# A change to a kernel

A Trainium2 kernel in raw Bass. Each change is traced through the code before it is run; then its result is given, and at the end why.

## The inputs

From the reference program:

~~~python
D_MODEL = 2048
BATCH = 1
SEQ = 256
DEPTH = 1
DEC_BATCH = 8
DEC_SEQ = 4
PAST_LEN = 2048
PAGE_SIZE = 128
GDN_HEADS = 8
GDN_DK = 128
GDN_DV = 128
GDN_CONV = 4
MLSTM_HEADS = 8
MLSTM_DK = 128
MLSTM_DV = 128
D_FF = 5632
FFN_CONV = 3
CHUNK = 64
EPS = 1e-6
GDN_QK = GDN_HEADS * GDN_DK
GDN_V = GDN_HEADS * GDN_DV
GDN_QKV = 2 * GDN_QK + GDN_V
ML_QK = MLSTM_HEADS * MLSTM_DK
ML_V = MLSTM_HEADS * MLSTM_DV
ML_QKV = 2 * ML_QK + ML_V
IN_SIZES = (GDN_QKV, GDN_V, GDN_HEADS, GDN_HEADS, ML_QKV, MLSTM_HEADS, MLSTM_HEADS, ML_V, D_MODEL, D_MODEL)
IN_COLS = sum(IN_SIZES)
kernel_name = 'hybrid_gdn_mlstm_convffn_step'
~~~

The reference program's inputs, by name, type and shape:

~~~text
x_prompt: float32 [1, 256, 2048]
x_sample: float32 [8, 4, 2048]
state_gdn_conv: float32 [1, 8, 3, 3072]
state_gdn_S: float32 [1, 8, 8, 128, 128]
state_ml_C: float32 [1, 8, 8, 128, 128]
state_ml_n: float32 [1, 8, 8, 128]
state_ml_m: float32 [1, 8, 8]
state_ffn_conv: float32 [1, 8, 2, 11264]
norm_mix_w: float32 [1, 2048]
w_in: float32 [1, 2048, 12320]
gdn_conv_w: float32 [1, 4, 3072]
gdn_A_log: float32 [1, 8]
gdn_dt_bias: float32 [1, 8]
gdn_norm_w: float32 [1, 128]
w_branch_a: float32 [1, 1024, 2048]
ml_b_i: float32 [1, 8]
ml_b_f: float32 [1, 8]
w_branch_b: float32 [1, 1024, 2048]
w_out: float32 [1, 2048, 2048]
norm_ffn_w: float32 [1, 2048]
w_up: float32 [1, 2048, 11264]
ffn_conv_w: float32 [1, 3, 11264]
w_down: float32 [1, 5632, 2048]
norm_final_w: float32 [2048]
~~~

## The kernel

This version passes the check below. Parts that the changes do not touch are left out, as marked.

~~~python
import concourse.bass as bass
from concourse import mybir
from concourse.alu_op_type import AluOpType as ALU
from contextlib import ExitStack
P = 128
F32 = mybir.dt.float32
F32R = mybir.dt.float32r
ACT = mybir.ActivationFunctionType
EPS = 1e-6
NEG = -1e30
SIG_MIN = -40.0
EXP_LN = "natural_log_exp_and_others"
# ... lines 13 to 19 left out
class Steps:
    def __init__(self, sem, names):
        self.sem, self.names, self.at = sem, names.split(), 0
        assert len(set(self.names)) == len(self.names)
    def done(self, name):
        assert self.names[self.at % len(self.names)] == name, (name, self.names[self.at % len(self.names)])
        self.at += 1
        return self.sem, 1
    def after(self, name, r=0):
        return self.sem, r * len(self.names) + self.names.index(name) + 1
    def before(self, r):
        return self.sem, r * len(self.names)
# ... lines 32 to 41 left out
def build(nc, a, o):
    D = a["w_in"].shape[1]
    KT = D // P
    TP = a["x_prompt"].shape[1]
    NB, L = a["x_sample"].shape[0], a["x_sample"].shape[1]
    TS = NB * L
    T = TP + TS
    CH = 128
    NCH = TP // CH
    H = a["state_gdn_S"].shape[2]
# ... lines 52 to 56 left out
    GW, FW = GPAD + TP + NB * GS, FPAD + TP + NB * FS
    GV, FV = GW - GPAD, FW - FPAD
# ... lines 59 to 67 left out
    QSCALE = float(P) ** -0.5
    PARTS = [(P, 0, 0), (P, P, 1), (TS, TP, 2)]
# ... lines 70 to 74 left out
    MR = 2 * T + TS + NB
# ... lines 76 to 83 left out
    m_scr = nc.dram_tensor("mlstm_rows", [H, MR], F32, kind="Internal").ap()
    q_gate, q_branch, q_out, q_ffn = 16, 24, 28, 32
# ... lines 86 to 92 stand in the diff
        end = nc.sbuf_usable_end
        top = (nc.sbuf_base + 31) // 32 * 32
        def size_of(shape):
# ... lines 96 to 99 left out
        class Region:
            def __init__(self, at, nbytes):
                self.at, self.end = at, at + nbytes
                assert self.end <= end, (self.end, end)
            def put(self, name, shape, dt=F32):
                n = size_of(shape)
                assert self.at + n <= self.end, (name, self.at + n - self.end)
                t = nc.alloc_sbuf_tensor_at(name, shape, dt, offset=self.at)
                self.at += n
                return t
# ... lines 110 to 112 left out
        b_gq = b_lo + 4 * 4 * P * 4
        n_gq = 37152
# ... lines 115 to 123 left out
        def tiles(name, at, n, dt=F32):
            return nc.alloc_sbuf_tensor_at(name, [P, n, T], dt, offset=at)
        zm = tiles("mqkvo", b_zm, 4 * H)
# ... lines 127 to 143 left out
        mx = Region(b_mx, end - b_mx)
        ident = mx.put("ident", [P, P])
        ones = mx.put("ones", [P, P])
        incl = mx.put("mask_chunk", [P, P])
# ... lines 148 to 153 stand in the diff
        wn = mx.put("norm_w", [P, 3, KT])
        wgn = mx.put("gdn_norm_w_t", [P, 1])
        eps = mx.put("eps_col", [P, 1])
# ... lines 157 to 165 left out
        s1 = Region(b_e, 2 * H * TB)
        g_row, m_row = s1.put("gdn_rows_sb", [H, 3, T]), s1.put("mlstm_rows_sb", [H, MR])
# ... lines 168 to 177 stand in the diff
        gq = [sx.put(f"gdn_qkv{i}", [P, 3, GW]) for i in range(2)]
        sg_at = sx.at
        sg = sx.put("sig", [P, 3 * GV + T])
        s6 = Region(sg_at, size_of([P, 3 * GV + T]))
        rn = s6.put("rn", [P, 2, T])
        sq = s6.put("sq", [P, 2, T])
        qkv = sx.put("qkv", [P, 3, T])
        grow = sx.put("gdn_rows_b", [P, 3, T])
        s2 = Region(sx.at, 4 * TB)
        dec, bd, nt0, psb = (sx.put(n, [P, T]) for n in ("decay", "beta_decay", "nt0", "p_sb"))
        cv = s2.put("conv_out", [P, 3 * GV])
# ... lines 189 to 204 stand in the diff
        ss = sy.put("S_sample", [P, NB, P])
        oldr = sy.put("gdn_old", [P, 3 * H, OLD])
        g_lrow = sy.put("gdn_last_rows", [NR, 3, P])
        s8 = Region(b_scr, n_scr)
        kw, vt = s8.put("kw", [P, 3, P]), s8.put("vt", [P, 3, P + 1])
# ... lines 210 to 215 stand in the diff
        ctn = s8.put("ct_n", [P, P + 1])
        cout = s8.put("C_prompt", [P, P])
# ... lines 218 to 224 stand in the diff
        u_out = s10.put("ffn_last_sel", [P, 8, FPAD * (1 + NB)])
        u_lrow = s10.put("ffn_last_rows", [FPAD * (1 + NB), 2, NG])
# ... lines 227 to 235 left out
        ps = ctx.enter_context(nc.psum_tensor("products", [P, 4, NG], F32))
        pm = ctx.enter_context(nc.psum_tensor("mixer", [P, 4, NG], F32))
        bo, bw, bu = pm[:, 3], ps[:, 2], ps[:, 3]
        def sem(name):
            return ctx.enter_context(nc.semaphore(name))
# ... lines 241 to 248 left out
        stored, ss_out, cs_out = sem("outputs_stored"), sem("S_stored"), sem("C_stored")
        lrow_out, y_out = sem("last_rows_stored"), sem("y_stored")
        st_a = Steps(sem("start_act"), "sq0 sq1 sq2 lnp lns expp exps " + " ".join(f"hi{f}" for f in range(KT)) + " smhi")
        st_d = Steps(sem("start_dve"), "xs0 xs1 xs2 cw nw ns old0 old1 old2 " + " ".join(f"lo{f}" for f in range(KT)) + " smlo")
# ... lines 253 to 280 stand in the diff
        vt_ones, uu_zero = sem("vt_ones_set"), sem("u_pads_zero")
        br_d = Steps(sem("branch_dve"), "s0 s1 lo0 lo1 s2 s3 lo2 lo3")
        ot_t = Steps(sem("out_pe"), "x0 x1 x2 x3")
# ... lines 284 to 304 left out
        def spaced(ap, step):
            return bass.AP(tensor=ap.tensor, offset=ap.offset, ap=list(ap.ap)[:-1] + [[step, NB], [1, L]])
        def one(t, i):
# ... lines 308 to 313 stand in the diff
            eng.nop(nofuse=True)
        def freed(g, m):
            return bank_free, 4 * g + (m + 5)
        def in_place(kind, i, m=3):
            return freed(QUAD_OF[kind, i], m)
# ... lines 319 to 331 left out
        def _(sp):
# ... lines 333 to 434 left out
        def _(pool):
            made = [0]
            def done(instruction):
                made[0] += 1
                instruction.then_inc(consts, 1)
                pool.wait_ge(consts, made[0])
            def keep(t, pattern, base, channel, fill=0.0, op=ALU.is_ge):
                done(pool.affine_select(out=t, in_=t, compare_op=op, fill=fill, base=base,
                                        pattern=pattern, channel_multiplier=channel))
# ... lines 444 to 459 left out
            for k in range(NLEV):
# ... lines 461 to 464 left out
                keep(half, [[-2 * s, P // (2 * s)], [0, s]], 0, 1)
                keep(half, [[2 * s, P // (2 * s)], [0, s]], s - 1, -1)
# ... lines 467 to 472 stand in the diff
                    pool.wait_ge(*prep_d.after("cv23", h - 2))
                    pool.wait_ge(*prep_a.after("c2", h - 2))
                    pool.wait_ge(*prep_p.after("lb", h - 2))
                old = oldr[:].rearrange("p (t h) n -> p h t n", h=H)[:, h]
# ... lines 477 to 483 stand in the diff
                    pool.wait_ge(*prep_t.after("last", h - 1))
                pool.tensor_copy(g_last[:, :, 0:GPAD], g[:, :, TP:TP + GPAD]).then_inc(*prep_p.done("la"))
# ... lines 486 to 492 left out
                pool.tensor_scalar(sg[:, 0:3 * GV], cv[:], SIG_MIN, None, ALU.max).then_inc(*prep_p.done("clamp"))
# ... lines 494 to 496 left out
                pool.tensor_tensor(z[:], z[:], sg[:, 3 * GV:], ALU.mult).then_inc(*prep_p.done("zz"))
# ... lines 498 to 500 left out
                pool.tensor_tensor(sq[:], qkv[:, 0:2], qkv[:, 0:2], ALU.mult).then_inc(*prep_p.done("sq"))
                pool.wait_ge(grow_in, 16 * (h + 1))
                if h >= 2:
                    pool.wait_ge(*scan_d.before(h - 1))
                    pool.wait_ge(*scan_p.before(h - 1))
# ... lines 506 to 513 stand in the diff
                pool.wait_ge(*scan_a.after("vn_s", h))
                if h:
                    pool.wait_ge(*scan_t.before(h))
                else:
# ... lines 518 to 525 stand in the diff
                pool.tensor_tensor(ss[:], ss[:], ec[:, NCH:].unsqueeze(2).to_broadcast([P, NB, P]), ALU.mult)\
                    .then_inc(*scan_p.done("sse"))
                yield 17
                pool.wait_ge(*scan_d.after("go", h))
# ... lines 530 to 540 stand in the diff
                                   ALU.mult).then_inc(*mp.done("cs"))
            pool.wait_ge(*st_d.after("old2"))
# ... lines 543 to 592 left out
        def _(act):
# ... lines 594 to 627 left out
            def gates_rows():
# ... lines 629 to 642 left out
                nc.scalar.activation(g_row[:, 2], sp_out[:, 1], ACT.Exp, scale=-1.0).then_inc(*gate_a.done("beta"))
                yield 12
# ... lines 645 to 650 stand in the diff
                yield 15
# ... lines 652 to 667 left out
            def evacuate(t):
                (kind, i), m = ORDER[t // 4], t % 4
                act.wait_ge(blocks, 4 * (t + 1))
                src = ps[:, t % 2, 0:T]
# ... lines 672 to 694 left out
                else:
# ... lines 696 to 698 left out
                    if m == 0 and i == 5:
                        for steps in (scan_d, scan_a, scan_p, scan_t):
                            act.wait_ge(*steps.before(H))
# ... lines 702 to 708 stand in the diff
                act.wait_ge(*old_p.before(h + 1))
                for steps in (prep_d, prep_p, prep_t):
                    act.wait_ge(*steps.before(h))
                for t in range(3):
                    nc.scalar.activation(cv[:, t * GV:(t + 1) * GV], g[:, t, 0:GV], ACT.Copy,
                                         scale=gcw[:, 0, t * H + h:t * H + h + 1]).then_inc(*prep_a.done(f"c{t}"))
# ... lines 715 to 739 left out
                act.wait_ge(*prep_a.after("rn1", h))
                nc.scalar.activation(rn[:], rn[:], ACT.Exp, scale=-0.5).then_inc(*prep_a.done("rn2"))
                yield 10
# ... lines 743 to 759 stand in the diff
                    if l == 1:
                        nc.scalar.activation(psb[0:TS, TP:T], pm[0:TS, 2, TP:T], ACT.Copy).then_inc(*prep_a.done("psb1s"))
                    nc.scalar.activation(psb[:, 0:TP], pm[:, 2, 0:TP], ACT.Copy).then_inc(*prep_a.done(f"psb{l}"))
# ... lines 763 to 765 left out
            def scan(h):
# ... lines 767 to 772 left out
                act.wait_ge(*scan_t.after("T1", h))
# ... lines 774 to 783 stand in the diff
                nc.scalar.activation(sqo[:], bo[:, 0:T], ACT.Square).then_inc(*scan_a.done("sqo"))
# ... lines 785 to 815 left out
            def mlstm(i):
                yield 0
                act.wait_ge(*md_.after("Ds", i))
                nc.scalar.activation(md[:, 0:TP + P], md[:, 0:TP + P], ACT.Exp).then_inc(*ma.done("d1"))
                nc.scalar.activation(md[0:TS, TP + P:], md[0:TS, TP + P:], ACT.Exp).then_inc(*ma.done("d2"))
# ... lines 821 to 832 stand in the diff
                    nc.scalar.activation(cts[:, 4 * half:4 * half + 4].rearrange("p b k -> p (b k)"), bank,
                                         ACT.Copy).then_inc(*ma.done(f"ct{half}"))
# ... lines 835 to 856 left out
                act.wait_ge(*md_.after("ho", i))
                nc.scalar.activation(one(mh_hi, i), mh[:], ACT.Copy).then_inc(*ma.done("hi"))
# ... lines 859 to 865 stand in the diff
                if slot and slot % 4 == 0:
# ... lines 867 to 896 left out
            with act.Fori(0, 4) as i:
# ... lines 898 to 901 left out
                def evacuate(m, done):
                    act.wait_ge(*freed(i + g_out, m))
                    nc.scalar.activation(one(f_hi, 4 * i + m), one(x2, 4 * i + m), ACT.Copy,
                                         scale=wn[:, 1, bass.ds(4 * i + m, 1)]).then_inc(*ot_a.done(f"hi{m}"))
# ... lines 906 to 913 left out
            for c, n in enumerate(CHUNKS):
                def up(i, tail_next):
                    r = i + g0
                    def tap(dst, m, name, offset):
                        act.wait_ge(*freed(2 * i + (g + (offset > 0)), m))
                        nc.scalar.activation(dst[:, m], uu[:, m, 0:FV], ACT.Copy,
                                             scale=fcw[:, 0, bass.ds(4 * r + (m + offset), 1)]).then_inc(*up_a.done(f"{name}{m}"))
# ... lines 921 to 970 left out
        def _(dve):
            tt, tc, ts, stt = nc.vector.tensor_tensor, nc.vector.tensor_copy, nc.vector.tensor_scalar, nc.vector.scalar_tensor_tensor
# ... lines 973 to 985 left out
            nc.vector.tensor_copy(n_s[:].rearrange("p b h -> p (b h)"), pm[:, 0, 256:256 + NB * H]).then_inc(*st_d.done("ns"))
# ... lines 987 to 998 left out
            def g(name, instruction):
                instruction.then_inc(*gate_d.done(name))
                step(gate_d, name)
# ... lines 1002 to 1009 left out
            def gates_rows():
# ... lines 1011 to 1043 left out
                g("gl2", tt(seqd(e_row[:]), seqd(G)[..., L - 1:].to_broadcast([H, NB, L]), seqd(G), ALU.subtract))
                yield 15
# ... lines 1046 to 1052 stand in the diff
                g("b1", tc(b_row[:, 0:CH], cum[1][:, 1, 0:CH]))
                g("b2", ts(b_row[:, CH:TP], cum[1][:, 1, CH:TP], cum[1][:, 1, CH - 1:CH], None, ALU.add))
# ... lines 1055 to 1061 left out
                cm_p, cm_s = cmx[0][:], cmx[1][:]
# ... lines 1063 to 1078 left out
                yield 26
                g("sw1", ts(cm_p[:, 0:TP], c_row[:, 0:TP], mxl[:, 0:1], None, ALU.subtract))
# ... lines 1081 to 1094 stand in the diff
                    if then:
                        step(prep_d, name, h)
# ... lines 1097 to 1113 left out
                cv3, sg3 = cv[:].rearrange("p (t g) -> p t g", t=3), sg[:, 0:3 * GV].rearrange("p (t g) -> p t g", t=3)
# ... lines 1115 to 1141 left out
                def part(t, n, cc):
# ... lines 1143 to 1172 left out
                yield 24
                dve.wait_ge(*prep_t.after("xx6", h))
# ... lines 1175 to 1181 stand in the diff
                dve.wait_ge(*scan_t.after("u0", h))
                dve.wait_ge(ss_out, 32 * h)
# ... lines 1184 to 1192 left out
                d("rs", stt(r_s[:], bw[0:TS, 3 * P:], nbeta[0:TS, 2, h:h + 1], bv[0:TS, 2], ALU.mult, ALU.add))
                yield 16
# ... lines 1195 to 1204 stand in the diff
                yield 19
                dve.wait_ge(*scan_a.after("hi", h))
# ... lines 1207 to 1214 left out
            def mlstm(i):
                def d(name, instruction):
                    instruction.then_inc(*md_.done(name))
# ... lines 1218 to 1256 left out
                dve.wait_ge(*ma.after("so3", i))
                d("ho", tt(mh[:], mh[:], so[:], ALU.mult))
# ... lines 1259 to 1267 stand in the diff
            front(dve, lambda slot: split_lo(0, slot + 3, 4),
                  [Lane(0, gates_rows())] + [Lane(PREP_AT[h], prepare(h)) for h in range(H)]
# ... lines 1270 to 1316 left out
            for c, n in enumerate(CHUNKS):
# ... lines 1318 to 1378 left out
                else:
                    for i in range(4):
                        at = 4 * n * i
# ... lines 1382 to 1389 left out
        def _(pe):
            mm = nc.tensor.matmul
            def turn(out, in_, n):
                return nc.tensor.transpose(out, in_, ident[0:n, 0:n])
# ... lines 1394 to 1414 left out
            def gates_rows():
                yield 2
                pe.wait_ge(*st_d.after("smlo"))
                for k in range(KT):
                    last = product(pm[:, 3, 0:T], sm_hi[:, k], sm_lo[:, k], h_hi[:, k], h_lo[:, k], k == 0, k == KT - 1)
# ... lines 1420 to 1439 stand in the diff
                pe.wait_ge(*prep_d.before(h))
                for t in range(3):
# ... lines 1442 to 1446 left out
                for t in range(2):
                    last = mm(pm[:, t, 0:T], ones[:], sq[:, t], start=True, stop=True)
                last.then_inc(*prep_t.done("norm"))
# ... lines 1450 to 1456 stand in the diff
                    pe.wait_ge(*gate_d.after("nbB"))
                for n, t0, c in PARTS:
                    cc = slice(t0, t0 + n)
# ... lines 1460 to 1466 stand in the diff
                last.then_inc(*prep_t.done("kq"))
                yield 12
                pe.wait_ge(*prep_d.after("xt2", h))
                for n, t0, c in PARTS:
# ... lines 1471 to 1483 stand in the diff
                        cc = slice(t0, t0 + n)
                        last = mm(pm[0:n, 2, cc], nt[0:n, cc], xx[0:n, 0, cc], start=True, stop=True)
# ... lines 1486 to 1488 left out
                    for n, t0, c in parts:
                        cc = slice(t0, t0 + n)
# ... lines 1491 to 1501 left out
                for c in range(NCH):
                    last = mm(pm[0:64, 1, 64 * c:64 * c + 64], psb[64:P, 64 * c:64 * c + 64], xx[64:P, 1, P * c + 64:P * c + P],
# ... lines 1504 to 1510 stand in the diff
                pe.wait_ge(*scan_d.before(h))
                pe.wait_ge(*scan_a.before(h))
# ... lines 1513 to 1524 left out
                mm(bw[:, 2 * P:3 * P], xx[:, 1, c1], rr[:], start=True, stop=True).then_inc(*scan_t.done("T1"))
                yield 6
# ... lines 1527 to 1533 stand in the diff
                mm(bo[:, c1], S[:], qe[:, c1], start=True, stop=False)
# ... lines 1535 to 1563 stand in the diff
                if i == 0:
# ... lines 1565 to 1575 stand in the diff
                mm(pm[0:TS, 2, TP + P:MS], k_t[:, TP:T], q_t[:, TP:T], start=True, stop=True).then_inc(*mt.done("kq"))
                yield 1
                pe.wait_ge(cs_in, 16 * (i + 1))
                for half, bank in enumerate((pm[:, 3], bw)):
                    for b in range(4):
                        last = turn(bank[:, b * P:(b + 1) * P], cs[i % 2][:, 4 * half + b], P)
# ... lines 1582 to 1588 stand in the diff
                    last = mm(pm[:, bank, P:TP], lhs[1], mpt[:, TP:TP + P], start=False, stop=True)
                last.then_inc(*mt.done("num"))
# ... lines 1591 to 1597 left out
                for b in range(NB):
                    cc = slice(b * L, b * L + L)
# ... lines 1600 to 1603 left out
                pe.wait_ge(*md_.after("ns2", i))
# ... lines 1605 to 1613 stand in the diff
                if j == 0:
                    pe.wait_ge(bank_free, t + 3)
                pe.wait_ge(lo_ready, slot + 1)
                for k in range(4):
                    kk = 4 * j + k
# ... lines 1619 to 1623 left out
            def column_tile(q, b0, n, bank, free, x_hi, x_lo, ring, mixer=None, stages=0, b_all=0, n_all=16, x_last=None):
                pe.wait_ge(bank_free, free)
                for j in range(n):
# ... lines 1627 to 1629 left out
                    hi, lo = ring_slot(whi, whi2, b0 + j, ring), ring_slot(wlo, wlo2, b0 + j, ring)
                    for k in range(4):
                        kk = 4 * j + k
# ... lines 1633 to 1648 left out
            with pe.Fori(0, 4) as i:
                for u in range(4):
                    x_hi, x_lo = ((go_hi, go_lo), (mh_hi, mh_lo))[u % 2]
                    pe.wait_ge(bank_free, 8 * i + (4 * g_branch + 2 * u + 2))
                    for j in range(4):
                        pe.wait_ge(lo_ready, 16 * (i + q_branch) + (4 * u + j + 1))
                        for k in range(4):
                            kk = 2 * j + k // 2
# ... lines 1657 to 1744 left out
~~~

## The check

Each version is built for the chip and then run in the instruction-level simulator with its race detector on. The run must end, and the outputs must be finite and agree with the reference within bounds. A version can fail by a data race, a semaphore race, a deadlock, NaN or inf, wrong values, a read of memory that it has not written, or a refusal by the build. The simulator fills memory that was never written with NaN and refuses most reads of bytes that still belong to an earlier tile. The race detector takes semaphore waits and drains, with what follows from them, as order. Queue order serves between TensorE's matmuls and transposes, except in the row-tile case below; on another engine it does not order a compute instruction's write after an earlier compute instruction's read, whatever the distance. It also counts as data races, when nothing orders them, two engines on one PSUM bank and 32-partition quadrant, reads included; two matmuls from different row tiles of one tiling mode into one bank and quadrant; and two Pool instructions in which different Q7 cores both read or both write the same 16 partitions, the cores being counted from each operand's start partition. A wait on an engine's compute instruction covers its earlier compute instructions. Most reads of SBUF or PSUM bytes last written under another tensor's name are refused, padding included.

## Change 1, to the kernel above

~~~diff
--- before.py
+++ after.py
@@ -86,7 +86,7 @@
     g_gate, g_branch, g_out, g_ffn = 16, 24, 32, 36
     assert len(ORDER) == q_branch
     CHUNKS = [4, 4, 3]
-    N_CONST = 5 + 4 * 2 - 1 + 4 * 6 + 3 + 1
+    N_CONST = 5 + 4 * 2 - 1 + 4 * 6 + 3 + 1 + 9 + 5
     N_STORED, N_GROW, N_LROW = 4, 2 * H, 2 * H + 4 * sum(CHUNKS)
     ctx = ExitStack()
     with ctx:
@@ -148,6 +148,7 @@
         incl_s = mx.put("mask_seq", [TS, TS])
         lev = mx.put("mask_level", [P, NLEV, P])
         seq = mx.put("seq_of", [TS, NB])
+        seq2, seq4 = mx.put("seq_of_pair", [P, 2]), mx.put("seq_of_four", [2 * TS, 4])
         gcw = mx.put("gdn_conv_w_t", [P, GC, 3 * H])
         cols = mx.put("token_cols", [P, 5, 3, H])
         nbeta = mx.put("minus_beta", [P, 3, H])
@@ -168,10 +169,11 @@
         sp_in, sp_out = s1.put("sp_in", [H, 3, T]), s1.put("sp_out", [H, 3, T])
         c_row, e_row = s1.put("c_row", [H, T]), s1.put("e_row", [H, T])
         b_row, mmx = s1.put("b_row", [H, T]), s1.put("m_max", [H, T])
-        s1b = Region(b_gq + n_gq - 4224, 4224)
+        s1b = Region(b_gq + n_gq - 1376, 1376)
         mxl, m_new, f_row = s1b.put("m_last", [H, 1 + NB]), s1b.put("m_new", [H, 1 + NB]), s1b.put("b_last", [H, 1 + NB])
         ig = s1b.put("ig", [H, T])
         s1c = Region(b_zm + 24 * TB, 8 * TB)
+        e4, sw4 = s1c.put("e_sample_4", [H, P]), s1c.put("sw_sample_4", [H, P])
         cum = [s1c.put(f"cum{i}", [H, 2, T]) for i in range(2)]
         cmx = [s1c.put(f"cum_max{i}", [H, T]) for i in range(2)]
         sx, sy = Region(b_gq, n_gq), Region(b_scr, n_scr)
@@ -189,16 +191,19 @@
         at_, nt1 = bd, dec
         handed = []
         for par, reg in enumerate((sx, sy)):
-            qe, ke, pt = (reg.put(f"{n}_{par}", [P, T]) for n in ("qe", "ke", "pt"))
+            kq = reg.put(f"ke_qe_{par}", [P, 2, T])
+            ke, qe, pt = kq[:, 0], kq[:, 1], reg.put(f"pt_{par}", [P, T])
             kg, bv = (reg.put(f"{n}_{par}", [P, 3, P]) for n in ("kg", "bv"))
             xx = reg.put(f"x_xt_{par}", [P, 2, T])
             ec = reg.put(f"eg_last_{par}", [P, NCH + NB])
-            handed.append((qe, ke, pt, kg, bv, xx, ec))
-        vnm = sx.put("v_new_by_seq", [TS, NB, P])
+            x4 = reg.put(f"xt_sample_{par}", [TS, P])
+            handed.append((x4, kq, qe, ke, pt, kg, bv, xx, ec))
+        vnm = sx.put("v_new_by_seq", [2 * TS, 4, P])
+        k4 = sx.put("k_sample_4", [P, P])
         zt = [sy.put(f"z{i}", [P, T]) for i in range(3)]
         S, rr = sy.put("S", [P, P]), sy.put("resid", [P, P])
         vn = [sy.put(f"v_new{i}", [P, P]) for i in range(2)]
-        ks_s, r_s, vn_s = sy.put("ks_sample", [P, TS]), sy.put("resid_s", [TS, P]), sy.put("v_new_s", [TS, P])
+        ks_s, r_s, vn_s = sy.put("ks_sample", [P, 2, TS]), sy.put("resid_s", [TS, P]), sy.put("v_new_s", [P, P])
         gout, rso = sy.put("gdn_out", [P, T]), sy.put("rs_o", [P, T])
         sqo = rso
         g_last = sy.put("gdn_last_cols", [P, 3, NR])
@@ -210,6 +215,7 @@
         md = s8.put("m_decay", [P, MS])
         mpt = md
         mrow = s8.put("mlstm_rows_b", [P, MR])
+        kv4 = s8.put("kv_sample_4", [P, 2, P])
         qw, prd = s8.put("qw", [P, TS]), s8.put("qw_n", [P, TS])
         so = s8.put("sig_o", [P, T])
         dn, mh = s8.put("den", [P, T]), s8.put("mh", [P, T])
@@ -218,7 +224,7 @@
         cs = [s8.put(f"C_sample{i}", [P, NB, P]) for i in range(2)]
         cts_at = s8.at
         cts = s8.put("Ct_sample", [P, NB, P])
-        km = nc.alloc_sbuf_tensor_at("kw_by_seq", [TS, NB, P], F32, offset=cts_at)
+        km = nc.alloc_sbuf_tensor_at("kw_by_seq", [P, 2, P], F32, offset=cts_at)
         s10 = Region(b_scr, n_scr)
         xg = s10.put("x_group", [P, 3, NG])
         st_rows = s10.put("ffn_old_rows", [NB * FPAD, 2, NG])
@@ -253,28 +259,28 @@
         st_t = Steps(sem("start_pe"), "consts old " + " ".join(f"x{f}" for f in range(KT)) + " small")
         LEVELS = range(1, NLEV)
         old_p = Steps(sem("gdn_old_pool"), "put")
-        prep_a = Steps(sem("prep_act"), "c0 c1 c2 lr sg1 sg2 sg3 d1 d2 rn1 rn2 kg0 kg1 kg2 x0a x0b psb1s "
+        prep_a = Steps(sem("prep_act"), "c0 c1 c2 lr sg1 sg2 sg3 d1 d2 rn1 rn2 kg0 kg1 x0a x0b kg2 psb1s "
                        + " ".join(f"psb{l}" for l in LEVELS) + " psb6")
         prep_d = Steps(sem("prep_dve"), " ".join(f"cv{t}{j}" for j in range(1, GC) for t in range(3))
                        + " clampz qkv1 qkv2 d0 d1 d2 bd1 bd2 k q ke qe bv0 bv1 bv2 at1 at2 n0a n0b xt1 xt2 pt1 pt2 n1a n1b xx1s "
                        + " ".join(f"xx{l} n{l + 1}" for l in LEVELS[:-1]) + " xx5 xx6")
-        prep_p = Steps(sem("prep_pool"), "la lb clamp zz sq ec1 ec2")
-        prep_t = Steps(sem("prep_pe"), "last norm tr kk kq x0 " + " ".join(f"p{l} xx{l}" for l in LEVELS) + " p6 xx6")
+        prep_p = Steps(sem("prep_pool"), "la lb clamp zz sq ec1 ec2 k4 x4")
+        prep_t = Steps(sem("prep_pe"), "last norm tr kk kq x0 trs " + " ".join(f"p{l} xx{l}" for l in LEVELS) + " p6 xx6")
         scan_a = Steps(sem("scan_act"), "vn0 vn1 ks_s vn_s sqo rs1 rs2 hi")
         scan_d = Steps(sem("scan_dve"), "S0 R1 S1 rs go ss1 ss2 lo")
         scan_p = Steps(sem("scan_pool"), "vnm sse goz")
         scan_t = Steps(sem("scan_pe"), "T0 u0 k1 T1 ksS u1 trS TS oS nrm Ss1 Ss2")
-        ma = Steps(sem("mlstm_act"), "d1 d2 kw0 kw1 kw2 v0 v1 ct0 ct1 so1 so2 so3 abs cp hi")
-        md_ = Steps(sem("mlstm_dve"), "so D0 D0b D1 Ds pt1 pt2 qw prs C0 np ns ns2 mx rc h ho cs1 cs2 lo")
-        mp = Steps(sem("mlstm_pool"), "km cs")
+        ma = Steps(sem("mlstm_act"), "d1 d2 kw0 kw1 kw2 v0 ct0 ct1 so1 so2 so3 abs cp hi")
+        md_ = Steps(sem("mlstm_dve"), "so D0 D0b D1 Ds pt1 pt2 qw prs C0 np ns ns2 mx rc h ho cs1 cs2 cs3 cs4 lo")
+        mp = Steps(sem("mlstm_pool"), "kv4 km cs")
         mt = Steps(sem("mlstm_pe"), "ktr vtr kq ct0 ct1 num ns so cp C")
-        gate_a = Steps(sem("gates_act"), "expA abs exp ln beta eG er wi emt fw sw")
+        gate_a = Steps(sem("gates_act"), "expA abs exp ln beta eG er4 er wi emt fw sw")
         DOUBLE = range(7)
         gate_d = Steps(sem("gates_dve"), "ga gb mf mi sp g lf "
                        + " ".join(f"s{k}a s{k}b" + (f" s{k}c s{k}d" if k < 2 else "") for k in DOUBLE)
-                       + " G1 G2 gl1 gl2 colsA colsB nbA nbB b1 b2 b3 c "
+                       + " G1 G2 gl1 gl2 colsA colsB colsE nbA nbB b1 b2 b3 c "
                        + " ".join(f"x{k}a x{k}b" + (f" x{k}c x{k}d" if k < 2 else "") for k in DOUBLE)
-                       + " cm2 z0 mm1 mm2 bl1 bl2 ml1 ml2 mnew negmx wi1 emt fw sw1 sw2 ksc colsC colsD")
+                       + " cm2 z0 mm1 mm2 bl1 bl2 ml1 ml2 mnew negmx wi1 emt fw sw1 sw2 ksc4 ksc colsC colsD colsF")
         gate_t = Steps(sem("gates_pe"), "cols cols2")
         no_t, no_a = Steps(sem("n_pe"), "tr"), Steps(sem("n_act"), "s p")
         br_a = Steps(sem("branch_act"), "sa0 sa1 sb0 sb1 hi0 hi1 sa2 sa3 sb2 sb3 hi2 hi3")
@@ -308,6 +314,10 @@
             return t[:, bass.ds(i, 1)].rearrange("p a t -> p (a t)")
         def m_tiles(i):
             return (zm[:, i + s * H] for s in range(4))
+        def fourfold(ap):
+            return ap.unsqueeze(1).to_broadcast([ap.shape[0], P // TS, TS])
+        def in_four(ap):
+            return ap.rearrange("p (r t) -> p r t", t=TS)
         def to_all(rows, i, n):
             return bass.AP(tensor=rows.tensor, offset=rows.offset + i * n, ap=[[0, P], [1, n]])
         def apart(eng):
@@ -467,6 +477,12 @@
             done(pool.memset(seq[:], 1.0))
             keep(seq[:], [[-L, NB]], 0, 1)
             keep(seq[:], [[L, NB]], L - 1, -1)
+            for t, n in ((seq2, 2), (seq4, 4)):
+                done(pool.memset(t[:], 1.0))
+                for r in range(NB // n):
+                    part = t[r * TS:(r + 1) * TS]
+                    keep(part, [[-L, n]], -n * L * r, 1)
+                    keep(part, [[L, n]], n * L * r + L - 1, -1)
             assert made[0] == N_CONST
             def put_old(h):
                 if h >= 2:
@@ -477,7 +493,7 @@
                 pool.tensor_copy(seqs3(gq[h % 2][:, :, GPAD + TP:], GS, 0, GPAD),
                                  old.rearrange("p t (b s) -> p t b s", s=GPAD)).then_inc(*old_p.done("put"))
             def prepare(h):
-                ec, g, z = handed[h % 2][-1], gq[h % 2], zt[h % 3]
+                x4, xx, ec, g, z = handed[h % 2][0], *handed[h % 2][-2:], gq[h % 2], zt[h % 3]
                 yield 0
                 pool.wait_ge(*in_place("g", h))
                 if h:
@@ -506,8 +522,17 @@
                 pool.tensor_copy(ec[:, 0:NCH].unsqueeze(2), seqs(grow[:, 1, 0:TP], CH, CH - 1, CH)).then_inc(*prep_p.done("ec1"))
                 pool.tensor_copy(ec[:, NCH:].unsqueeze(2), seqs(grow[:, 1, TP:T], L, L - 1, L)).then_inc(*prep_p.done("ec2"))
                 yield 10
+                pool.wait_ge(*prep_d.after("k", h))
+                if h:
+                    pool.wait_ge(*prep_t.after("trs", h - 1))
+                pool.tensor_copy(in_four(k4[:]), fourfold(qkv[:, 1, TP:T])).then_inc(*prep_p.done("k4"))
                 if 2 <= h + 1 < H:
                     put_old(h + 1)
+                yield 15
+                pool.wait_ge(*prep_d.after("xx1s", h))
+                if h >= 2:
+                    pool.wait_ge(*scan_t.before(h - 1))
+                pool.tensor_copy(in_four(x4[:]), fourfold(xx[0:TS, 1, TP:T])).then_inc(*prep_p.done("x4"))
             def scan(h):
                 ec = handed[h % 2][-1]
                 yield 11
@@ -518,8 +543,8 @@
                     for steps in (gate_d, gate_a, gate_t):
                         pool.wait_ge(*steps.before(1))
                     pool.wait_ge(stored, 32)
-                pool.tensor_tensor(vnm[:], vn_s[:].unsqueeze(1).to_broadcast([TS, NB, P]),
-                                   seq[:].unsqueeze(2).to_broadcast([TS, NB, P]), ALU.mult).then_inc(*scan_p.done("vnm"))
+                pool.tensor_tensor(vnm[:], vn_s[0:2 * TS].unsqueeze(1).to_broadcast([2 * TS, 4, P]),
+                                   seq4[:].unsqueeze(2).to_broadcast([2 * TS, 4, P]), ALU.mult).then_inc(*scan_p.done("vnm"))
                 yield 13
                 pool.wait_ge(*scan_t.after("oS", h))
                 pool.wait_ge(*prep_p.after("ec2", h))
@@ -530,11 +555,23 @@
                 apart(pool)
                 pool.tensor_tensor(gout[:], gout[:], zt[h % 3][:], ALU.mult).then_inc(*scan_p.done("goz"))
             def mlstm(i):
+                yield -2
+                if i:
+                    pool.wait_ge(*mt.after("vtr", i - 1))
+                else:
+                    for steps in (prep_d, prep_a, prep_t, scan_d, scan_a, scan_t):
+                        pool.wait_ge(*steps.before(H))
+                    pool.wait_ge(ss_out, 32 * H)
+                    pool.wait_ge(lrow_out, 32 * H)
+                pool.wait_ge(*in_place("m", i))
+                kv = zm[:].rearrange("p (s h) t -> p h s t", h=H)[:, i, 1:3, TP:T]
+                pool.tensor_copy(kv4[:].rearrange("p s (r t) -> p s r t", t=TS),
+                                 kv.unsqueeze(2).to_broadcast([P, 2, P // TS, TS])).then_inc(*mp.done("kv4"))
                 yield 5
                 pool.wait_ge(*mt.after("so", i))
                 pool.wait_ge(*ma.after("kw2", i))
-                pool.tensor_tensor(km[:], kw[0:TS, 2].unsqueeze(1).to_broadcast([TS, NB, P]),
-                                   seq[:].unsqueeze(2).to_broadcast([TS, NB, P]), ALU.mult).then_inc(*mp.done("km"))
+                pool.tensor_tensor(km[:], kw[:, 2].unsqueeze(1).to_broadcast([P, 2, P]),
+                                   seq2[:].unsqueeze(2).to_broadcast([P, 2, P]), ALU.mult).then_inc(*mp.done("km"))
                 pool.wait_ge(mrow_in, 16 * (i + 1))
                 c = cs[i % 2]
                 pool.tensor_tensor(c[:], c[:], mrow[:, 2 * T + TS:].unsqueeze(2).to_broadcast([P, NB, P]),
@@ -645,6 +682,8 @@
                 act.wait_ge(*gate_d.after("G2"))
                 nc.scalar.activation(g_row[:, 1], g_row[:, 0], ACT.Exp).then_inc(*gate_a.done("eG"))
                 act.wait_ge(*gate_d.after("gl2"))
+                nc.scalar.activation(in_four(e4[:]), fourfold(e_row[:, TP:T]), ACT.Exp).then_inc(*gate_a.done("er4"))
+                act.wait_ge(*gate_a.after("er4"))
                 nc.scalar.activation(e_row[:], e_row[:], ACT.Exp).then_inc(*gate_a.done("er"))
                 act.wait_ge(*gate_a.after("eG"))
                 act.dma_start(g_scr, g_row[:].rearrange("h r t -> h (r t)")).then_inc(grow_out, 16)
@@ -702,7 +741,7 @@
                     to = one(gates, 4 * i + m)
                 nc.scalar.activation(to, src, ACT.Copy).then_inc(bank_free, 1)
             def prepare(h):
-                qe, ke, pt, kg, bv, xx, ec = handed[h % 2]
+                x4, kq, qe, ke, pt, kg, bv, xx, ec = handed[h % 2]
                 g = gq[h % 2]
                 yield 0
                 act.wait_ge(*in_place("g", h))
@@ -743,17 +782,17 @@
                 act.wait_ge(*prep_t.after("tr", h))
                 if h >= 2:
                     act.wait_ge(*scan_t.before(h - 1))
-                for n, _, c in PARTS:
-                    nc.scalar.activation(kg[0:n, c], pm[0:n, 0, c * P:(c + 1) * P], ACT.Copy,
-                                         scale=cols[0:n, 2, c, h:h + 1]).then_inc(*prep_a.done(f"kg{c}"))
+                for c in range(2):
+                    nc.scalar.activation(kg[:, c], pm[:, 0, c * P:(c + 1) * P], ACT.Copy, scale=cols[:, 2, c, h:h + 1]).then_inc(*prep_a.done(f"kg{c}"))
                 yield 12
                 if h + 1 < H:
                     act.wait_ge(*prep_d.after("qe", h))
                     act.wait_ge(*prep_p.after("ec2", h))
                     act.dma_start(grow[:].rearrange("p r t -> p (r t)"), to_all(g_scr, h + 1, 3 * T)).then_inc(grow_in, 16)
-                act.wait_ge(*prep_t.after("x0", h))
+                act.wait_ge(*prep_t.after("trs", h))
                 nc.scalar.activation(xx[:, 0, 0:TP], pm[:, 1, 0:TP], ACT.Copy).then_inc(*prep_a.done("x0a"))
                 nc.scalar.activation(xx[0:TS, 0, TP:T], pm[0:TS, 1, TP:T], ACT.Copy).then_inc(*prep_a.done("x0b"))
+                nc.scalar.activation(kg[:, 2], pm[:, 1, 3 * P:], ACT.Copy, scale=cols[:, 2, 2, h:h + 1]).then_inc(*prep_a.done("kg2"))
                 for l in LEVELS:
                     yield 2 * l + 11
                     act.wait_ge(*prep_t.after(f"p{l}", h))
@@ -774,10 +813,11 @@
                 nc.scalar.activation(vn[1][:], bw[:, 2 * P:3 * P], ACT.Copy).then_inc(*scan_a.done("vn1"))
                 yield 6
                 act.wait_ge(*scan_t.after("ksS", h))
-                nc.scalar.activation(ks_s[:], bu[:, 2 * P:2 * P + TS], ACT.Copy).then_inc(*scan_a.done("ks_s"))
+                nc.scalar.activation(ks_s[:].rearrange("p r (b t) -> p r b t", t=L),
+                                     bu[:, 2 * P:2 * P + 2 * TS].rearrange("p (b r t) -> p r b t", r=2, t=L), ACT.Copy).then_inc(*scan_a.done("ks_s"))
                 yield 10
                 act.wait_ge(*scan_t.after("TS", h))
-                nc.scalar.activation(vn_s[:], bu[0:TS, 2 * P + TS:3 * P + TS], ACT.Copy).then_inc(*scan_a.done("vn_s"))
+                nc.scalar.activation(vn_s[:], bu[:, 2 * P + 2 * TS:3 * P + 2 * TS], ACT.Copy).then_inc(*scan_a.done("vn_s"))
                 yield 13
                 act.wait_ge(*scan_t.after("oS", h))
                 act.wait_ge(*scan_d.before(h))
@@ -821,12 +861,10 @@
                 yield 1
                 act.wait_ge(*mt.after("ktr", i))
                 act.wait_ge(*mp.before(i))
-                for n, _, c in PARTS:
-                    nc.scalar.activation(kw[0:n, c], pm[0:n, 0, c * P:(c + 1) * P], ACT.Copy,
-                                         scale=cols[0:n, 4, c, i:i + 1]).then_inc(*ma.done(f"kw{c}"))
+                for c in range(3):
+                    nc.scalar.activation(kw[:, c], pm[:, 0, c * P:(c + 1) * P], ACT.Copy, scale=cols[:, 4, c, i:i + 1]).then_inc(*ma.done(f"kw{c}"))
                 act.wait_ge(*mt.after("vtr", i))
-                nc.scalar.activation(vt[:, 0:2, 0:P], pm[:, 1, 0:2 * P].rearrange("p (c n) -> p c n", c=2), ACT.Copy).then_inc(*ma.done("v0"))
-                nc.scalar.activation(vt[0:TS, 2, 0:P], pm[0:TS, 1, 2 * P:3 * P], ACT.Copy).then_inc(*ma.done("v1"))
+                nc.scalar.activation(vt[:, :, 0:P], pm[:, 1, 0:3 * P].rearrange("p (c n) -> p c n", c=3), ACT.Copy).then_inc(*ma.done("v0"))
                 yield 2
                 for half, bank in enumerate((pm[:, 3], bw)):
                     act.wait_ge(*mt.after(f"ct{half}", i))
@@ -859,7 +897,7 @@
                 yield 10
                 act.wait_ge(*ma.after("cp", i))
                 act.dma_start(o["p_C"][0, 0][i], cout[:]).then_inc(cs_out, 16)
-                act.wait_ge(*md_.after("cs2", i))
+                act.wait_ge(*md_.after("cs4", i))
                 act.dma_start(o["s_C"][0][:, i].rearrange("b v k -> v b k"), cs[i % 2][:]).then_inc(cs_out, 16)
             def weights(slot):
                 split_hi(0, slot + 3, 4)
@@ -1046,7 +1084,8 @@
                 dve.wait_ge(*gate_t.after("cols"))
                 col_view = pm[:, 2, 0:9 * H].rearrange("p (q c h) -> p q c h", q=3, c=3)
                 g("colsA", tc(cols[:, 0:3, 0:2], col_view[:, :, 0:2]))
-                g("colsB", tc(cols[0:TS, 0:3, 2], col_view[0:TS, :, 2]))
+                g("colsB", tc(cols[0:TS, 0:2, 2], col_view[0:TS, 0:2, 2]))
+                g("colsE", tc(cols[:, 2, 2], col_view[:, 2, 2]))
                 g("nbA", ts(nbeta[:, 0:2], cols[:, 1, 0:2], -1.0, None, ALU.mult))
                 g("nbB", ts(nbeta[0:TS, 2], cols[0:TS, 1, 2], -1.0, None, ALU.mult))
                 yield 16
@@ -1081,14 +1120,16 @@
                 g("sw2", tt(seqd(cm_p), seqd(c_row[:]), at_seq(mxl), ALU.subtract))
                 yield 29
                 dve.wait_ge(*gate_a.after("sw"))
+                g("ksc4", ts(in_four(sw4[:]), fourfold(cm_p[:, TP:T]), QSCALE, None, ALU.mult))
                 g("ksc", ts(cm_p, cm_p, QSCALE, None, ALU.mult))
                 yield 32
                 dve.wait_ge(*gate_t.after("cols2"))
                 col_view = pm[:, 3, 0:6 * H].rearrange("p (q c h) -> p q c h", q=2, c=3)
                 g("colsC", tc(cols[:, 3:5, 0:2], col_view[:, :, 0:2]))
-                g("colsD", tc(cols[0:TS, 3:5, 2], col_view[0:TS, :, 2]))
+                g("colsD", tc(cols[0:TS, 3, 2], col_view[0:TS, 0, 2]))
+                g("colsF", tc(cols[:, 4, 2], col_view[:, 1, 2]))
             def prepare(h):
-                qe, ke, pt, kg, bv, xx, ec = handed[h % 2]
+                x4, kq, qe, ke, pt, kg, bv, xx, ec = handed[h % 2]
                 q_, k_, v_ = (qkv[:, t] for t in range(3))
                 def d(name, instruction, then=False):
                     instruction.then_inc(*prep_d.done(name))
@@ -1175,7 +1216,7 @@
                 d("xx6", ts(xx[0:64, 1, 0:TP].rearrange("p (c t) -> p c t", c=2)[:, :, 64:],
                             pm[0:64, 1, 0:P].rearrange("p (c t) -> p c t", c=2), -1.0, None, ALU.mult))
             def scan(h):
-                qe, ke, pt, kg, bv, xx, ec = handed[h % 2]
+                x4, kq, qe, ke, pt, kg, bv, xx, ec = handed[h % 2]
                 def d(name, instruction):
                     instruction.then_inc(*scan_d.done(name))
                 yield 1
@@ -1195,10 +1236,9 @@
                 dve.wait_ge(*scan_a.after("rs2", h))
                 dve.wait_ge(*scan_a.before(h))
                 d("go", stt(gout[:], bo[:, 0:T], wgn[:], rso[:], ALU.mult, ALU.mult))
-                dve.wait_ge(*scan_p.after("sse", h))
-                for k, bank, at in ((0, bu, 16), (1, bw, 18)):
-                    if k:
-                        yield at
+                for k, bank, at in ((0, bu, 18), (1, bw, 18)):
+                    yield at
+                    dve.wait_ge(*scan_p.after("sse", h))
                     dve.wait_ge(*scan_t.after(f"Ss{k + 1}", h))
                     half = ss[:, 4 * k:4 * k + 4].rearrange("p b v -> p (b v)")
                     d(f"ss{k + 1}", tt(half, half, bank, ALU.add))
@@ -1259,9 +1299,9 @@
                 yield 8
                 dve.wait_ge(*mt.after("C", i))
                 dve.wait_ge(*mp.after("cs", i))
-                for k, bank in enumerate((pm[:, 3], bw)):
-                    half = cs[i % 2][:, 4 * k:4 * k + 4].rearrange("p b v -> p (b v)")
-                    d(f"cs{k + 1}", tt(half, half, bank, ALU.add))
+                for k, bank in enumerate((pm[:, 3], bw, pm[:, 2], pm[:, 1])):
+                    pair = cs[i % 2][:, 2 * k:2 * k + 2].rearrange("p b v -> p (b v)")
+                    d(f"cs{k + 1}", tt(pair, pair, bank[:, 0:2 * P], ALU.add))
                 yield 9
                 dve.wait_ge(*ma.after("hi", i))
                 d("lo", tt(one(mh_lo, i), mh[:], one(mh_hi, i).bitcast(F32), ALU.subtract))
@@ -1420,20 +1460,22 @@
                 last.then_inc(*st_t.done("small"))
                 yield 14
                 pe.wait_ge(consts, N_CONST)
-                def columns(bank, rows):
+                def columns(bank, rows, last_4):
                     for q, t in enumerate(rows):
                         for n, t0, c in PARTS:
-                            at0 = (3 * q + c) * H
-                            last = turn(bank[0:n, at0:at0 + H], t[:, t0:t0 + n], H)
+                            at0, in_ = (3 * q + c) * H, t[:, t0:t0 + n]
+                            if c == 2 and q == len(rows) - 1:
+                                n, in_ = P, last_4
+                            last = turn(bank[0:n, at0:at0 + H], in_, H)
                     return last
                 pe.wait_ge(*gate_d.after("gl2"))
                 pe.wait_ge(*gate_a.after("er"))
-                columns(pm[:, 2], (g_row[:, 0], g_row[:, 2], e_row[:])).then_inc(*gate_t.done("cols"))
+                columns(pm[:, 2], (g_row[:, 0], g_row[:, 2], e_row[:]), e4[:]).then_inc(*gate_t.done("cols"))
                 yield 31
                 pe.wait_ge(*gate_d.after("ksc"))
-                columns(pm[:, 3], (c_row[:], cmx[0][:])).then_inc(*gate_t.done("cols2"))
+                columns(pm[:, 3], (c_row[:], cmx[0][:]), sw4[:]).then_inc(*gate_t.done("cols2"))
             def prepare(h):
-                qe, ke, pt, kg, bv, xx, ec = handed[h % 2]
+                x4, kq, qe, ke, pt, kg, bv, xx, ec = handed[h % 2]
                 q_, k_, v_ = (qkv[:, t] for t in range(3))
                 yield 1
                 pe.wait_ge(*prep_p.after("lb", h))
@@ -1450,7 +1492,7 @@
                 yield 10
                 pe.wait_ge(*prep_d.after("q", h))
                 for t, src in ((0, k_), (1, v_)):
-                    for n, t0, c in PARTS:
+                    for n, t0, c in PARTS[:2 + t]:
                         last = turn(pm[0:n, t, c * P:(c + 1) * P], src[:, t0:t0 + n], P)
                 last.then_inc(*prep_t.done("tr"))
                 if h == 0:
@@ -1460,7 +1502,7 @@
                     last = mm(pm[0:n, 2, cc], k_[:, cc], k_[:, cc], start=True, stop=True)
                 last.then_inc(*prep_t.done("kk"))
                 yield 11
-                pe.wait_ge(*prep_a.after("kg2", h))
+                pe.wait_ge(*prep_a.after("kg1", h))
                 for n, t0, c in PARTS:
                     cc = slice(t0, t0 + n)
                     last = mm(pm[0:n, 0, cc], k_[:, cc], q_[:, cc], start=True, stop=True)
@@ -1471,13 +1513,15 @@
                     cc = slice(t0, t0 + n)
                     last = turn(pm[0:n, 1, cc], xx[0:n, 1, cc], n)
                 last.then_inc(*prep_t.done("x0"))
+                pe.wait_ge(*prep_p.after("k4", h))
+                turn(pm[:, 1, 3 * P:], k4[:], P).then_inc(*prep_t.done("trs"))
                 for l in LEVELS:
                     yield 2 * l + 11
                     nt = (nt0, nt1)[l % 2]
                     parts = PARTS if l == 1 else PARTS[:2]
                     if l == 1:
                         pe.wait_ge(*prep_d.after("n1b", h))
-                        pe.wait_ge(*prep_a.after("x0b", h))
+                        pe.wait_ge(*prep_a.after("kg2", h))
                     else:
                         pe.wait_ge(*prep_d.after(f"n{l}", h))
                     for n, t0, c in parts:
@@ -1504,7 +1548,7 @@
                               start=True, stop=True)
                 last.then_inc(*prep_t.done("xx6"))
             def scan(h):
-                qe, ke, pt, kg, bv, xx, ec = handed[h % 2]
+                x4, kq, qe, ke, pt, kg, bv, xx, ec = handed[h % 2]
                 c0, c1 = slice(0, P), slice(P, TP)
                 yield 0
                 pe.wait_ge(*prep_d.after("xx6", h))
@@ -1527,7 +1571,7 @@
                 pe.wait_ge(ss_in, 16 * (h + 1))
                 for b in range(NB):
                     cc = slice(TP + b * L, TP + b * L + L)
-                    last = mm(bu[:, 2 * P + b * L:2 * P + (b + 1) * L], ss[:, b], ke[:, cc], start=True, stop=True)
+                    last = mm(bu[:, 2 * P + 2 * b * L:2 * P + 2 * (b + 1) * L], ss[:, b], kq[:, :, cc], start=True, stop=True)
                 last.then_inc(*scan_t.done("ksS"))
                 yield 7
                 pe.wait_ge(*scan_a.after("ks_s", h))
@@ -1535,29 +1579,24 @@
                 mm(bo[:, c1], vn[1][:], pt[:, c1], start=False, stop=True)
                 mm(bu[:, P:2 * P], kg[:, 1], vn[1][:], start=True, stop=True).then_inc(*scan_t.done("u1"))
                 yield 8
-                turn(bw[0:TS, 3 * P:], ks_s[:], P).then_inc(*scan_t.done("trS"))
+                turn(bw[0:TS, 3 * P:], ks_s[:, 0], P).then_inc(*scan_t.done("trS"))
                 yield 10
                 pe.wait_ge(*scan_d.after("rs", h))
-                mm(bu[0:TS, 2 * P + TS:3 * P + TS], xx[0:TS, 1, TP:T], r_s[:], start=True, stop=True).then_inc(*scan_t.done("TS"))
+                pe.wait_ge(*prep_p.after("x4", h))
+                mm(bu[:, 2 * P + 2 * TS:3 * P + 2 * TS], x4[:], r_s[:], start=True, stop=True).then_inc(*scan_t.done("TS"))
                 yield 12
                 pe.wait_ge(*scan_a.after("vn_s", h))
-                mm(bo[:, TP:T], vn_s[:], pt[0:TS, TP:T], start=True, stop=False)
-                for b in range(NB):
-                    cc = slice(TP + b * L, TP + b * L + L)
-                    last = mm(bo[:, cc], ss[:, b], qe[:, cc], start=False, stop=b == NB - 1)
-                last.then_inc(*scan_t.done("oS"))
+                mm(bo[:, TP:T], vn_s[0:TS], pt[0:TS, TP:T], start=True, stop=False)
+                mm(bo[:, TP:T], ident[:], ks_s[:, 1], start=False, stop=True).then_inc(*scan_t.done("oS"))
                 yield 14
                 pe.wait_ge(*scan_a.after("sqo", h))
                 mm(bw[:, 0:T], ones[:], sqo[:], start=True, stop=True).then_inc(*scan_t.done("nrm"))
-                yield 15
+                yield 17
                 pe.wait_ge(*scan_p.after("vnm", h))
-                def sample_update(half, bank):
-                    mm(bank, kg[0:TS, 2], vnm[:, 4 * half:4 * half + 4].rearrange("p b v -> p (b v)"),
-                       start=True, stop=True).then_inc(*scan_t.done(f"Ss{half + 1}"))
-                sample_update(0, bu)
-                yield 17
                 pe.wait_ge(*scan_a.after("rs1", h))
-                sample_update(1, bw)
+                for k, bank in enumerate((bu, bw)):
+                    r = slice(k * TS, (k + 1) * TS)
+                    mm(bank, kg[r, 2], vnm[r].rearrange("p b v -> p (b v)"), start=True, stop=True).then_inc(*scan_t.done(f"Ss{k + 1}"))
             def mlstm(i):
                 q_t, k_t, v_t = (one(zm, s * H + i) for s in range(3))
                 yield 0
@@ -1565,11 +1604,12 @@
                     for steps in (prep_d, prep_a, scan_d, scan_a, scan_p):
                         pe.wait_ge(*steps.before(H))
                 pe.wait_ge(*in_place("m", i))
+                pe.wait_ge(*mp.after("kv4", i))
                 pe.wait_ge(*md_.before(i))
                 pe.wait_ge(*ma.before(i))
                 for src, bank, name in ((k_t, 0, "ktr"), (v_t, 1, "vtr")):
-                    for n, t0, c in PARTS:
-                        last = turn(pm[0:n, bank, c * P:(c + 1) * P], src[:, t0:t0 + n], P)
+                    for c, in_ in enumerate((src[:, 0:P], src[:, P:TP], kv4[:, bank])):
+                        last = turn(pm[:, bank, c * P:(c + 1) * P], in_, P)
                     last.then_inc(*mt.done(name))
                 mm(pm[:, 2, 0:TP], k_t[:, 0:P], q_t[:, 0:TP], start=True, stop=True)
                 mm(pm[:, 2, TP:TP + P], k_t[:, P:TP], q_t[:, P:TP], start=True, stop=True)
@@ -1582,7 +1622,7 @@
                     last.then_inc(*mt.done(f"ct{half}"))
                 yield 3
                 pe.wait_ge(vt_ones, 1)
-                pe.wait_ge(*ma.after("v1", i))
+                pe.wait_ge(*ma.after("v0", i))
                 pe.wait_ge(*md_.after("pt2", i))
                 for bank, lhs in ((0, (vt[:, 0, 0:P], vt[:, 1, 0:P])), (1, (ones[:], ones[:]))):
                     mm(pm[:, bank, 0:TP], lhs[0], mpt[:, 0:TP], start=True, stop=False)
@@ -1605,9 +1645,10 @@
                 turn(bu[:, 2 * P:3 * P], ctn[:, 0:P], P).then_inc(*mt.done("cp"))
                 yield 7
                 pe.wait_ge(*mp.after("km", i))
-                for half, bank in enumerate((pm[:, 3], bw)):
-                    last = mm(bank, vt[0:TS, 2, 0:P], km[:, 4 * half:4 * half + 4].rearrange("p b k -> p (b k)"),
-                              start=True, stop=True)
+                pe.wait_ge(*ma.after("abs", i))
+                for k, bank in enumerate((pm[:, 3], bw, pm[:, 2], pm[:, 1])):
+                    r = slice(k * TS, (k + 1) * TS)
+                    last = mm(bank[:, 0:2 * P], vt[r, 2, 0:P], km[r].rearrange("p b k -> p (b k)"), start=True, stop=True)
                 last.then_inc(*mt.done("C"))
             def weights(slot):
                 t, j = slot // 4, slot % 4
~~~

### Trace

1. The hunks, in order:
- `N_CONST` gains 9+5.
- `seq2` and `seq4` join `mx`.
- `s1b` shrinks from 4224 to 1376 bytes and moves up. `e4` and `sw4` join `s1c`.
- `ke`/`qe` become slices of `kq`. `x4` joins each handed set. `vnm` becomes [64,4,128], `k4` [128,128] is put after it in `sx`, and `ks_s` and `vn_s` grow.
- `kv4` is new, and `km` becomes [128,2,128] over `cts_at`.
- Step names change: `trs`, `k4`, `x4`, `kv4`, `cs3`, `cs4`, `er4`, `ksc4`, `colsE`, `colsF` are added, `v1` is dropped, and `kg2` moves.
- Helpers `fourfold` and `in_four` are added.
- Pool: masks, the `k4`/`x4`/`kv4` copies, and smaller `vnm` and `km` products.
- ACT: `er4`, `kg2` out of pm bank 1, two-fold `ks_s`, 128-row `vn_s`, whole `kw` and `vt`.
- DVE: `ksc4`, the last columns over 128 rows, later `ss1`, and four `cs` pairs.
- PE: fourfold transposes, doubled `ksS`, `oS` through `ident`, and sample updates by 32-row tiles into separate banks.

2. Constants. For `seq2`, n=2 and NB=8: 1 memset + 4*2 selects = 9. For `seq4`, 1 + 2*2 = 5. Both match the added terms. In row block r=3 of `seq2`, base -24 keeps local row p >= 24+4j, and the second select keeps p <= 27+4j, so j=0,1 give sequences 6 and 7. The starts 32, 64 and 96 are quadrant starts. The count closes.

3. Columns. `e4` is written by `er4` from `e_row` before the in-place `er`, and ACT waits on `er4` between them. PE waits on `er`, which covers `er4`. `sw4` is likewise written by `ksc4` before `ksc` rewrites `cm_p`, a write after a read on one engine. `g` calls `step(gate_d, name)` after every instruction; its body is left out, but its arguments name the instruction just issued. Size of `s1c`: 512+512+2*2304+2*1152 = 7936, under 8*1152 = 9216.

4. Row tiles in the scan. `Ss1` uses rows 0-31 into `bu`, and `Ss2` rows 32-63 into `bw`. `bw` last took the K=128 `nrm`, which ACT read in `rs1`; PE waits on `rs1`. `bu` was read by `vn_s`, and PE waits on `vnm`, which follows `vn_s`. The banks differ, so the two row tiles do not meet. `kg[r,2]` and `vnm[r]` start on the same partitions. `kg2` covers 128 rows, since `colsE` does.

5. The mLSTM updates use rows 0, 32, 64 and 96 into pm3, bw, pm2 and pm1. Row block k, pair j is sequence 2k+j, and `cs` pairs are `2k:2k+2`, which agree. pm1 held the denominator; the wait on `abs` is added for it. pm2's last printed reader is `pt2`, waited on before `num`. The next head's writes wait on `md_.before(i+1)`, past `cs4`.

6. `ksS` writes 8 columns per sequence from `kq[:, :, cc]`: the [2,4] order is unpicked by `(b r t) -> r b t`. Column range for b=7: 256+56 to 256+64, inside the 64 used. `TS` then takes 320:448. `oS` adds `ks_s[:,1]`, the qe product, through `ident`. Right values.

7. Addresses in `sx`. The shrunken `s1b` shares bytes with its tail, so which tensors lie there? With T=288, TB=1152 and 32-byte rounding, taking GPAD=3 and GS=7 from the convolution of width 4: GW=315 and GV=312.
- `gq`: 3780 rounds to 3808, twice, 7616.
- `sg`: (936+288)*4 = 4896, reaching 12512.
- `qkv` 3456 gives 15968; `grow` 3456 gives 19424; four [P,T] tiles 4608 give 24032.

Old handed set: 3*1152 + 2*1536 + 2304 + 64 = 8896, reaching 32928. The old `s1b` start is 37152-4224 = 32928, exactly the old `vnm` start, which confirms the sizes. Within `sx`, the old `s1b` therefore lay over `vnm` and slack only.

8. New handed set: 8896+512 = 9408, reaching 33440. `vnm` is 4*128*4 = 2048, to 35488. `k4` is 512, to 36000. The region end 37152 still holds it. The new `s1b` starts at 37152-1376 = 35776:
- `mxl` 35776-35840, `m_new` 35840-35904, `f_row` 35904-35968 (36 bytes each, rounded to 64).
- `ig` 35968-37120.

`k4` at 35488-36000 thus covers all of `mxl`, `m_new` and `f_row`, and the first 32 bytes of `ig`, on partitions 0-7. `vnm` no longer touches `s1b` at all.

9. Does something order the first `k4` write after the gates? The old tenant of those bytes, `vnm`, has at h=0 in Pool's scan the waits `for steps in (gate_d, gate_a, gate_t): pool.wait_ge(*steps.before(1))` and `pool.wait_ge(stored, 32)`. They stayed with `vnm`. The `k4` write has only `pool.wait_ge(*prep_d.after("k", h))` and, for h>0, `trs`. It stands at slot 10 of prepare(0), before Pool's scan(0) at slot 11 of a later lane.

10. Can the `k` wait imply it? It covers DVE work issued before `k`. The gates lane runs to `yield 32`: `sw1` reads `mxl` at 26, and `sw2` reads it after that. PE's prepare(0) waits only on gates' `nbB` (slot 15), after its `tr`, so preparing head 0 is meant to overlap the gates. `PREP_AT` is left out, so the exact interleaving is unseen. Even with `k` after the last gates read on DVE, `stored` counts DMAs that the scan wait required before reuse of this region; the output `m_new` lies in it. The Trainium skill on DMA says only the full completion increment shows that a transfer is done, and no printed wait of prepare(0) names `stored`. The `grow_in` wait reaches back only to `g_row`, whose DMA starts after `eG`, early in the gates.

11. So the Pool `k4` write is unordered with gates accesses to `mxl`/`m_new`/`f_row` or with the store that reads them. If the `k4` write comes between a gates write and its read, the gates would also read bytes under another name. The conflicting accesses themselves come first as a race.

12. Remaining: `x4` waits on `xx1s` and, for h>=2, on the scan of h-2; its bytes are below 35776 for parity 0. `kv4` at i=0 waits for both GDN lanes and their stores. These close.

13. Weighing: the tile values and the row-tile banks hold. The 224-byte overlap of `k4` with `s1b` is fixed by arithmetic, and its guard sits on another tensor. The forecast is a data race at head 0, with a read of another tensor's bytes as the lesser alternative.

Verdict before the run: it fails with a data race (chance of passing: 9 in 100).

### Result

The version failed with a data race.

~~~text
RaceCondition: Single-core race (core 0)
READ(m_last_108) without proper synchronization with prior op WRITE(k_sample_4_145) which is Pool instruction #73, but this READ is only synchronized with Pool instructions through #70.
Prior Instruction I-987 :  PL TensorCopy wait:S[prep_dve]>=18 out=[dt.float32@k_sample_4_145_set:[[128, 128], [1, 128]]] in=[dt.float32@qkv_123_set+544:[[864, 128], [0, 4], [1, 32]]]  update:S[prep_pool]++1
Current Instruction I-6440 : DVE TensorScalarPtr out=[dt.float32@cum_max0_116_set:[[288, 8], [1, 256]]] in=[dt.float32@c_row_104_set:[[288, 8], [1, 256]], dt.float32@m_last_108_set:[[9, 8], [1, 1]]] op0=AluOpType.subtract reverse0=False op1=AluOpType.bypass reverse1=False apply_transpose=False is_tensor_scalar_addr=False is_scalar_tensor_tensor=False is_tensor_tensor_scan=False negate_second_output=False  update:S[gates_dve]++1
~~~

## Trying a fix

Steps 8 to 11 found it: Pool #73 is the head-0 `k4` copy, and the DVE read of `m_last_108` is `sw1`, ordered only through Pool #70. Waiting for the gates before `k4` could deadlock PE's queue, so here `k4` leaves these bytes to the guarded `vnm`.

~~~diff
--- before.py
+++ after.py
@@ -199,6 +199,6 @@
             x4 = reg.put(f"xt_sample_{par}", [TS, P])
             handed.append((x4, kq, qe, ke, pt, kg, bv, xx, ec))
+        k4 = sx.put("k_sample_4", [P, P])
         vnm = sx.put("v_new_by_seq", [2 * TS, 4, P])
-        k4 = sx.put("k_sample_4", [P, P])
         zt = [sy.put(f"z{i}", [P, T]) for i in range(3)]
         S, rr = sy.put("S", [P, P]), sy.put("resid", [P, P])
~~~

With the sizes of steps 7 and 8, `k4` takes 33440 to 33952, below the start of `s1b` at 35776. `vnm` takes 33952 to 36000 and overlaps `s1b`, but its head-0 waits for all three gates counters and `stored` already stand before its first write. The space total is unchanged. The remaining risk is a later fault, such as in the `mlstm` copies or the scratch layout, that this early race hid. Chance of passing: 82 in 100.

The patched version passed the check.

The pass confirms the swap: `k4` leaves `s1b`, and `vnm` takes the shared bytes behind waits already printed. It cures the fault, adds no wait and gives up no part of the change. The printed lines show no second place to mend. That a wait before `k4` "could deadlock PE's queue" rests partly on the left-out `PREP_AT` and was not run. The patched version was not run on a chip.

## Why change 1 failed

The deciding rule comes from the code and the check: conflicting accesses by two engines to shared bytes need an order between them, whatever names the bytes carry. Before the change, of the tensors in `sx`, `s1b` lay only over the old `vnm` and slack, behind that tensor's own waits.

The Trainium skill's overview calls unsynchronised access to one memory a real hazard. A chip could take key values for the mLSTM maxima and compute wrong weights (not run).

The trace in hindsight. The forecast was right, and by the real cause. The deciding steps 8 and 9 hold. The byte sums recount, given the assumed GPAD of 3 and GS of 7, which step 7 checked against the old start of `vnm`. Step 10 left the interleaving open because `PREP_AT` is left out; the result settles it, with the gates' read of `mxl` behind `k` on DVE and unordered with the copy. The lesser alternative in step 11, a read of bytes under another name, rests on the same overlap, was not reported, and cannot arise from that overlap in the patched version. Whether the `stored` transfer also raced stays open.

To carry over. When a region laid over another is shrunk or a buffer is added at its tail, add up the bytes to see which tensor now shares them, and check that the new tenant's first write is ordered after every earlier use of those bytes under another name; a wait that guarded the old tenant does this only if it still comes before that write.
